# A change to a kernel

A Trainium2 kernel in raw Bass. Each change is traced through the code before it is run; then its result is given, and at the end why.

## The inputs

From the reference program:

~~~python
D_MODEL = 1024
BATCH = 1
SEQ = 512
DEPTH = 2
N_A = DEPTH // 2
N_B = DEPTH - N_A
H_A = 4
DK_A = D_MODEL // H_A
DV_A = 2 * DK_A
WIDTH_A = H_A * DV_A
CHUNK = 128
ROPE_BASE_A = 10000.0
H_B = 16
QK_NOPE = 128
QK_ROPE = 64
V_HEAD = 128
Q_LORA = 768
KV_LORA = 512
WIDTH_B = H_B * V_HEAD
Q_BLOCK = 128
ROPE_BASE_B = 10000.0
IN_A = H_A * DK_A * 2 + WIDTH_A + WIDTH_A
IN_B = Q_LORA + WIDTH_B
DEEPNORM_ALPHA = (2.0 * DEPTH) ** 0.25
DEEPNORM_BETA = (8.0 * DEPTH) ** -0.25
DEPTH_2 = 1
MIX_WIDTH = D_MODEL
POOL_WIDTH = MIX_WIDTH // 2
POOL_WINDOWS = (2, 4, 8, 16)
N_POOL_GROUPS = len(POOL_WINDOWS)
POOL_GROUP = POOL_WIDTH // N_POOL_GROUPS
NA_WIDTH = MIX_WIDTH - POOL_WIDTH
NA_HEAD_DIM = 64
NA_HEADS = NA_WIDTH // NA_HEAD_DIM
GRID_W = 64
WIN_ROWS = 8
WIN_COLS = 16
COL_BLOCK = 16
COL_BAND = 2 * WIN_COLS
N_COL_BLOCKS = GRID_W // COL_BLOCK
D_FF = 4 * D_MODEL
IN_WIDTH = POOL_WIDTH + 3 * NA_WIDTH
EPS = 1e-6
_drawn_inputs = setup_inputs
def setup_inputs(seed=0):
    out = dict(first_inputs(seed))
    for name, value in second_inputs(seed + 1).items():
        if name != "x":
            out[name + "_2"] = value
    return out
def setup_inputs(seed=0):
    import zlib
    import numpy as np
    out = dict(_drawn_inputs(seed))
    spreads = {}
    factors = {'b_q_norm': 8.0,
     'kv_norm': 8.0,
     'norm_mix_g_2': 4.723,
     'norm_mlp_g_2': 3.364,
     'final_g_2': 2.868}
    for name, (base, spread) in spreads.items():
        noise = np.random.default_rng([zlib.crc32(name.encode()), seed]).standard_normal(out[name].shape)
        drawn = base * np.exp(spread * noise) if base else spread * noise
        out[name] = __import__('jax').numpy.asarray(drawn.astype(out[name].dtype))
    for name, factor in factors.items():
        out[name] = (out[name] * factor).astype(out[name].dtype)
    return out
~~~

## The kernel

This version passes the check below. Parts that the changes do not touch are left out, as marked.

~~~python
from collections import namedtuple
from contextlib import ExitStack
import numpy as np
import concourse.bass as bass
from concourse import mybir
F32 = mybir.dt.float32
F32R = mybir.dt.float32r
BF16 = mybir.dt.bfloat16
ALU = mybir.AluOpType
ACT = mybir.ActivationFunctionType
AX = mybir.AxisListType.X
P = 128
SEQ = 512
DM = 1024
TT = SEQ // P
KX = DM // P
# ... lines 17 to 19 left out
MASKED = -1e30
HA, DKA, DVA = 4, 256, 512
# ... lines 22 to 25 left out
PAIRS = HB // 2
SCALE_B = float(NOPE + ROPE) ** -0.5
# ... lines 28 to 31 left out
BLK = 16
# ... lines 33 to 35 left out
BAND_START = [min(max(j * BLK - 8, 0), GRID - BAND) for j in range(NBLK)]
# ... lines 37 to 43 left out
PANEL = 2304
PAN = 2048
# ... lines 46 to 50 left out
L0 = M0 + 3 * PAIRS
WO = L0 + 8
UP = WO + 4
END = UP + 16
# ... lines 55 to 64 left out
AO = Seven(2, 0, 0, END, 0, (8, 8, 8, 8), ((0, 1), (2, 3), (4, 5), (6, 7), (0, 1), (2, 3), (6, 7)))
BO = Seven(2, 14, 14, END + 8, 8, (36, 36, 36, 36), ((2, 3), (4, 5), (6, 7), (0, 1), (2, 3), (4, 5), (6, 7)))
# ... lines 67 to 69 left out
GATHERS, COPIES = 16, 4
# ... lines 71 to 78 left out
SPLITS = 9
# ... lines 80 to 86 left out
MORE = 2 * (SPLITS * HA - B0)
# ... lines 88 to 106 left out
def program(nc, t, out):
    with ExitStack() as ctx:
# ... lines 109 to 115 left out
        bank = [ctx.enter_context(nc.psum_tensor(f"bank{i}", [P, 512], F32)) for i in range(8)]
        stage = [sb(f"stage{i}", [P, PANEL]) for i in range(2)]
# ... lines 118 to 264 left out
        w_hi = sem("w_hi")
        w_lo = sem("w_lo")
# ... lines 267 to 277 left out
        xt_t = sem("xt_t")
        xt_hi = sem("xt_hi")
        xt_lo = sem("xt_lo")
        y_done = sem("y_done")
# ... lines 282 to 396 left out
        d_sum = sem("d_sum")
# ... lines 398 to 400 left out
        d_ev = sem("d_ev")
# ... lines 402 to 461 left out
        up_r1, up_s3, up_s2, up_s4 = (hid[:, 16 + 2 * k:18 + 2 * k, :].rearrange("p t (a n) -> p (t a) n", a=2)
# ... lines 463 to 481 left out
        def parts(p):
            if p in APART:
                return whi_a, wlo_a
            i = (p + sum(p > b for b in APART)) % 2
            return whi[i], wlo[i]
# ... lines 487 to 509 left out
        def _(sp):
            def load(p, width=PAN, n=0):
                if p >= 2:
                    sp.wait_ge(w_lo, 2 * n + 2 * (p - 1))
# ... lines 514 to 517 left out
            for c, r in enumerate(FIRST_W):
                sp.dma_start(stage[0][:, r], t["w"][0, :, r]).then_inc(first[c] if c < 4 else a_ld[0], 16)
# ... lines 520 to 547 left out
            def seven_load(st, d):
                f, g = divmod(d, st.dq)
                if d >= 3:
                    sp.wait_ge(d_tlo, 2 * (st.at + d - 2))
                if g == 0 and SUMMED[f] is not None:
                    sp.wait_ge(t_sum, 16 * st.ready[SUMMED[f]])
                sp.dma_start(seven_stage(st, d)[:, 0:PAN], seven_panel(st, f, g)).then_inc(d_ld[(st.at + d) % 3], 16)
# ... lines 555 to 562 left out
            for p in range(B0, M0 - 1):
                if p < B0 + 2:
                    sp.wait_ge(d_tlo, 2 * (AO.at + 13 + p - B0))
# ... lines 566 to 580 left out
            sp.wait_ge(w_lo, 2 * (L0 - 1))
            seven_load(BO, 0)
            store(PAIRS - 2)
            sp.wait_ge(w_lo, 2 * L0)
# ... lines 585 to 598 left out
            for p in range(L0, L0 + 6):
                if p < L0 + 2:
                    sp.wait_ge(d_tlo, 2 * (BO.at + 13 + p - L0))
# ... lines 602 to 621 left out
            def up_load(n):
# ... lines 623 to 626 left out
                elif n < 3:
                    sp.wait_ge(w_lo, 2 * (WO + 2 + n))
# ... lines 629 to 640 left out
            for d in range(7 * DN.dq):
                if d < 3:
                    sp.wait_ge(d_tlo, 2 * (DN.at + d - 2))
# ... lines 644 to 651 left out
        def _(pool):
            def split_lo(p, width=PAN, n=0):
                for s in range(2):
                    pool.wait_ge(w_hi, 2 * n + (MORE + 2 * p + s + 1))
                    r = slice(s * width // 2, (s + 1) * width // 2)
                    hi, lo = parts(p)
                    pool.tensor_tensor(lo[:, r], stage[p % 2][:, r], hi[:, r].bitcast(F32), ALU.subtract
                                       ).then_inc(w_lo, 1)
# ... lines 660 to 664 left out
            def sum_step(st, i, copies, base):
# ... lines 666 to 668 left out
                elif k == 1:
                    add_to_sum(st, 2, g, block_panel(st, 3, g), copies[0], 0)
                elif k == 2:
# ... lines 672 to 678 left out
            def weights_lo(st, d):
                hi, lo = seven_parts(st, d)
                for b in range(2):
                    r = slice(b * PAN // 2, (b + 1) * PAN // 2)
                    pool.wait_ge(d_thi, 2 * (st.at + d) + b + 1)
# ... lines 684 to 696 left out
            for c, r in enumerate(FIRST_W):
                pool.wait_ge(f_hi, c + 1)
                pool.tensor_tensor(wlo[0][:, r], stage[0][:, r], whi[0][:, r].bitcast(F32), ALU.subtract
# ... lines 700 to 703 left out
            for h in range(HA):
                for j in BY_POOL:
                    if h and j != A_B22:
                        head_lo(h, j)
                    if j in (A_B22, A_B11):
                        for i in SUMS_AT.get((h, j), ()):
                            if i < 4:
                                sum_step(AO, i, (4, 8), 0)
                            else:
                                add_to_sum(AO, 1 if i < 6 else 3, i % 2, sum_panel(AO, 0 if i < 6 else 1, i % 2), 8,
                                           4 if i < 6 else 6)
            pool.wait_ge(g_plo, 10 * HA)
            pool.sem_inc(w_lo, 2 * B0 - 10 * HA)
            weights_lo(AO, 0)
            pool.wait_ge(t_sum, 16 * 8)
            pool.wait_ge(w_lo, 2 * (B0 + 1))
# ... lines 720 to 724 left out
            for m in range(3 * PAIRS):
# ... lines 726 to 728 left out
                elif m == 3:
                    up_sum(1, 3)
                if 3 <= m < 11:
                    sum_step(BO, m - 3, (28, 28), 16)
# ... lines 733 to 740 stand in the diff
                pool.wait_ge(w_hi, MORE + 2 * p + s // 2 + 1)
                last = pool.tensor_tensor(lo[:, r], stage[p % 2][:, r], hi[:, r].bitcast(F32), ALU.subtract)
                if s % 2:
                    last.then_inc(w_lo, 1)
# ... lines 745 to 752 left out
            for m in range(12):
                if m == 0:
                    band_lo(1)
                if m in (2, 3):
                    quarter(L0 + 6, 2 * (m - 2))
                    quarter(L0 + 6, 2 * (m - 2) + 1)
                if m == 5:
                    band_lo(2)
                if m in (6, 7):
                    quarter(L0 + 7, 2 * (m - 6))
                    quarter(L0 + 7, 2 * (m - 6) + 1)
# ... lines 764 to 780 left out
        def _(pe):
            def panel(p, nk):
                return [w[:, 0:PANEL // nk * nk if nk == KQ else PAN].rearrange("p (k n) -> p k n", k=nk)
                        for w in parts(p)]
            def need(p, n, nk, k):
                if k in (0, nk // 2):
                    pe.wait_ge(w_lo, 2 * n + (2 * p + 1 + (k > 0)))
            def tiles(p, n, nk, parts, moving, lo, hi, before, signal, ready=None):
                wh, wl = panel(p, nk)
                for m in range(lo, hi):
                    before(m)
                    for k in range(nk):
# ... lines 793 to 795 left out
                        if ready:
                            pe.wait_ge(ready[0], k + 1)
                            pe.matmul(parts[m][:, :], wh[:, k, c], moving[0][:, k, :], start=k == 0, stop=False)
                            pe.matmul(parts[m][:, :], wl[:, k, c], moving[0][:, k, :], start=False, stop=False)
                            pe.wait_ge(ready[1], k + 1)
                            last = pe.matmul(parts[m][:, :], wh[:, k, c], moving[1][:, k, :], start=False,
                                             stop=k == nk - 1)
                            continue
                        last = split_dots(pe, parts[m][:, :], wh[:, k, c], wl[:, k, c],
                                          moving[0][:, k, :], moving[1][:, k, :], k == 0, k == nk - 1)
                    last.then_inc(signal, 1)
            def token_tiles(p, n, nk, k0, dst, start, stop, before, signal):
                wh, wl = panel(p, nk)
# ... lines 809 to 829 left out
            def first_product(src, ready, count, round_, p, signal, turned):
                def half(c, q, k0=0, k1=4):
                    wh, wl = panel(p + c, 4)
                    pe.wait_ge(xt_lo, KX * round_ + 2 * q + c + 1)
# ... lines 834 to 859 left out
            def seven(st, d, blocks, dst=None, c0=0, c1=512, start=False):
# ... lines 861 to 864 left out
                for kk in range(PK):
                    if kk % 2 == 0:
                        pe.wait_ge(d_tlo, 2 * (st.at + d) + kk // 2 + 1)
# ... lines 868 to 874 left out
            def seven_free(n, f, last):
# ... lines 876 to 879 left out
                elif f == 6:
                    pe.wait_ge(d_ev, GATHERS * n + last)
# ... lines 882 to 974 left out
            for k in range(KX):
# ... lines 976 to 978 left out
                pe.wait_ge(xt_hi, k + 1)
# ... lines 980 to 984 left out
                pe.wait_ge(xt_lo, k + 1)
# ... lines 986 to 995 left out
            for d in range(13):
# ... lines 997 to 1007 left out
                seven(AO, d, (0, 1)).then_inc(d_pe, 1)
            seven(AO, 13, (0,)).then_inc(d_end, 1)
            turn_x(xres, n_x, 0, 0)
            seven(AO, 13, (1,)).then_inc(d_pe, 1)
# ... lines 1012 to 1020 left out
            for q in range(TT):
                pe.wait_ge(b_clo, q + 1)
                r = slice(q * P, (q + 1) * P)
                for k in range(KX):
                    if q == 0 and k in (0, 3):
                        pe.wait_ge(w_lo, 2 * (M0 - 1) + 1 + (k > 0))
# ... lines 1027 to 1047 left out
            with pe.Fori(0, PAIRS // 2) as it:
                for s in range(2):
# ... lines 1050 to 1089 left out
                    def turn(e, i):
# ... lines 1091 to 1094 left out
                        at = (q - kt) * P + (256 if kt == 3 else 0)
# ... lines 1096 to 1137 left out
            for d in range(13):
# ... lines 1139 to 1145 left out
                seven(BO, d, (0, 1)).then_inc(d_pe, 1)
            seven(BO, 13, (0,)).then_inc(d_end, 1)
            turn_x(h_tok, r_h, 0, 0)
            seven(BO, 13, (1,)).then_inc(d_pe, 1)
# ... lines 1150 to 1205 left out
            def pairs(i):
# ... lines 1207 to 1209 left out
                elif i == 0:
# ... lines 1211 to 1224 left out
            def turns(m):
                if m >= 2:
                    pe.wait_ge(e_tlo, m - 1)
                elif m == 0:
# ... lines 1229 to 1252 left out
            tiles(L0 + 2, 0, KX, O[0:], (xhi, xlo), 0, 2, nothing, l_u)
# ... lines 1254 to 1298 left out
            for q, j in LAST:
                if q == 3:
                    turn_x(h2_tok, r_h, TT, j)
                for b, kk, c in products(q, j):
# ... lines 1303 to 1306 left out
                    if j == 1 and kk == 1:
                        last.then_inc(y_done, 1)
                if (q, j) == (3, 0):
                    last.then_inc(half_done, 1)
            def up_product(i, f):
# ... lines 1312 to 1318 stand in the diff
                for kk in range(PK):
                    c = slice(512 * c0 + kk * P, 512 * c0 + (kk + 1) * P)
                    last = split_dots(pe, bank[4 * (i % 2) + b][:, half * HALF:(half + 1) * HALF], wh[:, c], wl[:, c],
                                      x_hi[:, kk, :], x_lo[:, kk, :], kk == 0, kk == PK - 1)
                return last
            turn_x(h2_tok, r_h, TT, 2)
            pe.wait_ge(xt_hi, 3 * KX + 8)
            for i in range(UPN):
# ... lines 1327 to 1336 stand in the diff
                    last = up_product(i, f)
                    if f == 5 or k == 6:
                        last.then_inc(u_m, 2 if f == 5 and k == 6 else 1)
            for d in range(7 * DN.dq - 2):
# ... lines 1341 to 1343 left out
                elif g == 0 and f >= 4:
# ... lines 1345 to 1351 left out
            pe.wait_ge(d_ev, GATHERS * 2 + 16)
            seven(DN, d + 1, (1,), bank[0][:, 0:256], 256, 512, True).then_inc(d_end, 1)
        @block.scalar
        def _(act):
            def split_hi(p, used=None, count=0, width=PAN, n=0):
# ... lines 1357 to 1359 left out
                for s in range(2):
                    r = slice(s * width // 2, (s + 1) * width // 2)
                    act.activation(parts(p)[0][:, r], stage[p % 2][:, r], ACT.Copy).then_inc(w_hi, 1)
            def copy(dst, src, signal, scale=1.0):
                act.activation(dst, src, ACT.Copy, scale=scale).then_inc(signal, 1)
            def operand_hi(st, d):
# ... lines 1366 to 1368 left out
                if SUM_OF[f] is not None:
                    act.wait_ge(d_sum, st.sums + (2 * UPN + 8 if st is DN else 0) + st.dq * SUM_OF[f] + g + 1)
                copy(operand_parts(st, d)[0], operand(st, d), d_shi)
            def weights_hi(st, d):
                act.wait_ge(d_ld[(st.at + d) % 3], loads(st.at + d))
# ... lines 1374 to 1382 left out
            def up_hi(n, halves=(0, 1)):
                act.wait_ge(d_ld[(UA + n) % 3], loads(UA + n))
                act.wait_ge(d_sum, 19 if n == 2 else up_sums(n // 2) + n % 2 + 1)
                if n >= 3:
                    act.wait_ge(u_m, n - 2)
                for b in halves:
                    r = up_halves(n)[b]
                    copy(up_set(n)[1][:, r], up_set(n)[0][:, r], d_thi)
# ... lines 1391 to 1398 left out
            def copy_step(h, k):
                if k == 0 and h:
                    act.wait_ge(t_copy, 16 * (4 * h + 1))
                if h < 2:
                    i, g = (0, 2, 1, 3)[2 * h + k // 2], k % 2
                    act.dma_start(sum_panel(AO, i, g), block_panel(AO, (0, 3, 2, 1)[i], g)).then_inc(t_copy, 16)
                elif h == 2:
# ... lines 1406 to 1412 left out
            def norms(y0, ln=None, rms=None, squares_to=None, scratch=None, round_=None, next_panel=None, free=None, done=0,
                      free1=None):
                def deviation(q):
                    act.wait_ge(n_mu, TT * ln + q + 1)
                    act.activation(scratch[:, q % 2, :], xres[:, q, :], ACT.Square, bias=small[:, 0, q:q + 1],
                                   accum_out=small[:, 3, q:q + 1]).then_inc(n_ss, 1)
                    act.wait_ge(n_ss, TT * ln + q + 1)
                    act.activation(small[:, 1, q:q + 1], small[:, 3, q:q + 1], ACT.Sqrt, scale=1.0 / DM,
                                   bias=eps[:, 0:1]).then_inc(n_sd, 1)
                def root_mean_square(q):
# ... lines 1423 to 1426 left out
                    act.activation(small[:, 1, 4 + q:5 + q], small[:, 3, 4 + q:5 + q], ACT.Sqrt, scale=1.0 / DM,
                                   bias=eps[:, 1:2]).then_inc(r_sd, 1)
                def transposed(q, columns=(0, 1)):
                    for c in columns:
                        act.wait_ge(xt_t, KX * (round_ - 1) + 2 * q + c + 1)
                        copy(xhi[:, 4 * c:4 * c + 4, q * P:(q + 1) * P],
                             bank[2 * q + c][:, :].rearrange("p (k n) -> p k n", k=4), xt_hi)
                        if round_ == 3:
                            copy(up_x[:, 4 * c:4 * c + 4, q * P:(q + 1) * P],
                                 bank[2 * q + c][:, :].rearrange("p (k n) -> p k n", k=4), xt_hi)
                def second_hi(q):
                    act.wait_ge(xt_t, KX * (round_ - 1) + 2 * q + 2)
                    copy(xhi[:, 4:8, q * P:(q + 1) * P], bank[2 * q + 1][:, :].rearrange("p (k n) -> p k n", k=4), xt_hi)
                def plain(q):
                    act.wait_ge(xt_t, KX * (round_ - 1) + 2 * q + 1)
                    copy(up_a21[:, :, (q - 2) * P:(q - 1) * P], bank[2 * q][:, :].rearrange("p (k n) -> p k n", k=4), xt_hi)
                def sum_hi(f, src, sums):
                    act.wait_ge(d_sum, 19 + sums)
                    copy(up_operand(f)[0], src, xt_hi)
                if ln is None:
                    root_mean_square(0)
                    root_mean_square(1)
                    transposed(0, (0,))
                    root_mean_square(2)
# ... lines 1451 to 1468 stand in the diff
                    deviation(1)
                    split_hi(next_panel, free, done - 1)
                    transposed(0)
# ... lines 1472 to 1477 left out
                else:
                    deviation(0)
                    root_mean_square(0)
                    deviation(1)
                    split_hi(next_panel, free, done - 1)
# ... lines 1483 to 1490 stand in the diff
                    root_mean_square(3)
                    transposed(3)
            xt_view = xres[:, :, :].rearrange("p t (a n) -> p (t a) n", a=2)
            for c, x in enumerate(FIRST_X[0:3]):
                act.dma_start(xt_view[:, x, :], t["xT"][:, x, :]).then_inc(xt_ld[c], 16)
            for c, r in enumerate(FIRST_W):
                act.wait_ge(first[c] if c < 4 else a_ld[0], 16)
                copy(whi[0][:, r], stage[0][:, r], f_hi)
                act.wait_ge(xt_ld[c], 16)
                for k in range(FIRST_X[c].start, FIRST_X[c].stop):
                    copy(xhi[:, k, :], xt_view[:, k, :], xt_hi)
# ... lines 1502 to 1516 left out
            def head(h):
# ... lines 1518 to 1553 left out
                if h == HA - 1:
                    act.wait_ge(a_ot, 4 * h)
                    operand_hi(AO, 0)
                    operand_hi(AO, 1)
# ... lines 1558 to 1561 left out
                def tanh(q):
# ... lines 1563 to 1566 left out
                    act.activation(W[q % 2][:, :], gate[:, q, :], ACT.Tanh, scale=0.5).then_inc(a_th, 1)
                if h + 1 < HA:
                    head_hi(h + 1, AQ, (a_ld[0], 32 * h + 48), (a_m, 7 * h + 6))
                else:
                    act.wait_ge(a_m, 7 * h + 6)
                    weights_hi(AO, 0)
# ... lines 1573 to 1580 left out
                else:
                    act.wait_ge(a_m, 7 * HA)
                    weights_hi(AO, 1)
                    operand_hi(AO, 2)
                    weights_hi(AO, 2)
# ... lines 1586 to 1597 left out
            act.dma_start(rows[:, :, :], t["ln"][0]).then_inc(aux["rows"], 16)
# ... lines 1599 to 1642 left out
            def pairs(it, last=False):
                for s in range(2):
# ... lines 1645 to 1670 left out
                    def exps(e):
                        for i, q in enumerate(Q_ORDER):
                            w = (q + 1) * P
                            at = q * (q + 1) // 2 * P
# ... lines 1675 to 1682 left out
                    def tanh(m):
                        act.wait_ge(m_g, c(2, m + 3))
                        act.wait_ge(m_st[m], 32 * it + (16 * s + 16))
                        act.activation(gt[:, m, :], bank[0][:, :], ACT.Tanh, scale=0.5).then_inc(m_th, 1)
# ... lines 1687 to 1711 left out
            for d in range(2, 14):
# ... lines 1713 to 1716 left out
                if d == 7:
                    act.wait_ge(m_og, 2 * PAIRS + 2)
                    act.dma_start(rows2[:, :, :], t["ln"][1]).then_inc(aux["rows2"], 16)
                    act.dma_start(grow[:, :], t["grow"][0]).then_inc(aux["grow"], 16)
            act.activation(eps[:, 3:4], eps[:, 1:2], ACT.Sqrt)
            norms(TT, ln=1, rms=0, squares_to=h_tok, scratch=mixT[:, 0:4, :].rearrange("p (t a) n -> p t (a n)", a=2),
                  round_=2, next_panel=L0, free=d_pe, free1=d_pe, done=BO.at + 13)
# ... lines 1724 to 1789 left out
            def row_hi(p, s):
# ... lines 1791 to 1796 left out
                act.activation(parts(p)[0][:, r], stage[p % 2][:, r], ACT.Copy).then_inc(w_hi, 1)
# ... lines 1798 to 1812 left out
            for i in range(NS + 3):
                if i < NS:
# ... lines 1815 to 1817 left out
                    for e in range(2):
                        act.activation(nt[:, i % 3, e, :], bank[4 + i % 2][:, e * 256:(e + 1) * 256], ACT.Exp,
                                       scale=-1.0, bias=nsm[:, i % 3, 0, e:e + 1],
# ... lines 1821 to 1885 left out
            def hidden(i):
                act.wait_ge(u_r, i + 1)
                for h in range(2):
                    act.activation(hid[:, UPN * h + i, :], eight[:, 2 * h:2 * h + 2, :].rearrange("p a n -> p (a n)"),
                                   ACT.Relu, scale=1.0 - 2 * h).then_inc(u_s, 1)
# ... lines 1891 to 1893 left out
            for i in range(1, UPN):
# ... lines 1895 to 1900 left out
                up_hi(2 * i + 1)
# ... lines 1902 to 1905 left out
            for d in range(7 * DN.dq):
# ... lines 1907 to 1909 left out
                elif f == 4:
# ... lines 1911 to 1915 left out
                elif d == 2:
                    hidden(UPN - 1)
            squares = hid[:, 0:2 * TT, :].rearrange("p (t a) n -> p t (a n)", a=2)
            def scale_of(q, count):
# ... lines 1920 to 1923 left out
                act.activation(small[:, 1, 4 + q:5 + q], small[:, 3, 4 + q:5 + q], ACT.Sqrt, scale=1.0 / DM,
# ... lines 1925 to 1931 left out
            act.wait_ge(d_ev, GATHERS * 2 + 12)
# ... lines 1933 to 1940 left out
            act.activation(small[:, 1, 0:1], small[:, 3, 2:3], ACT.Sqrt, scale=1.0 / DM,
# ... lines 1942 to 1947 left out
        def _(dve):
            own = Own(dve, dv)
            def lo_of(dst, src, hi, signal):
                dve.tensor_tensor(dst, src, hi.bitcast(F32), ALU.subtract).then_inc(signal, 1)
            def lo_scaled(dst, src, scale, hi, signal):
                dve.scalar_tensor_tensor(out=dst, in0=src, scalar=scale, in1=hi.bitcast(F32), op0=ALU.mult,
                                         op1=ALU.subtract).then_inc(signal, 1)
            def combine(st, d):
# ... lines 1956 to 1961 left out
                elif f == 2:
                    ins = dve.tensor_tensor(a21, a22, a21, ALU.subtract)
                elif f == 3:
                    ins = dve.tensor_tensor(x, x, a22, ALU.add)
                elif f == 5:
# ... lines 1967 to 1969 left out
                ins.then_inc(d_sum, 1)
            def operand_lo(st, d):
                hi, lo = operand_parts(st, d)
                dve.wait_ge(d_shi, st.op + d + 1)
                lo_of(lo, operand(st, d), hi, d_slo)
            def weights_lo(st, d):
                dve.wait_ge(d_tlo, 2 * (st.at + d))
                hi, lo = seven_parts(st, d)
                for b in range(2):
                    r = slice(b * PAN // 2, (b + 1) * PAN // 2)
                    dve.wait_ge(d_thi, 2 * (st.at + d) + b + 1)
                    lo_of(lo[:, r], seven_stage(st, d)[:, r], hi[:, r], d_tlo)
            def remainders(st, d):
                operand_lo(st, d)
                for b in range(2):
                    r = slice(b * PAN // 2, (b + 1) * PAN // 2)
                    dve.wait_ge(d_thi, 2 * (st.at + d) + b + 1)
                    lo_of(seven_parts(st, d)[1][:, r], seven_stage(st, d)[:, r], seven_parts(st, d)[0][:, r], d_tlo)
                    if b == 0 and d + 1 < 7 * st.dq:
                        combine(st, d + 1)
            def gathers(st, n, d):
                wide = st is DN
                dq, x, y = st.dq, kept(st)[:, 0], kept(st)[:, 1]
                def onto(q, c, src, op, first=False, last=False):
# ... lines 1994 to 1996 left out
                    elif last:
# ... lines 1998 to 2002 left out
                    ins.then_inc(d_ev, 1)
                def done(f):
                    dve.wait_ge(d_pe, st.op + dq * (f + 1))
# ... lines 2006 to 2012 stand in the diff
                        onto(2 + a, 1, product(2, a), SUB, first=True)
                if d == at[1]:
                    for a in range(2):
                        onto(a, 1, product(2, a), SUB, first=True)
                if d == at[2]:
                    done(3)
                    dve.wait_ge(d_x, COPIES * n + 4)
                    for a in range(2):
                        dve.tensor_tensor(x[:, a, :], x[:, a, :], product(3, a), SUB).then_inc(d_ev, 1)
                if d == at[3]:
                    dve.wait_ge(d_ev, GATHERS * n + 6)
                    for a in range(2):
                        onto(a, 1, x[:, a, :], SUB)
                if d == at[4]:
                    for a in range(2):
                        dve.tensor_tensor(y[:, a, :], y[:, a, :], x[:, a, :], ADD).then_inc(d_ev, 1)
                if d == at[5]:
                    dve.wait_ge(d_ev, GATHERS * n + 10)
                    for a in range(2):
                        onto(2 + a, 1, y[:, a, :], SUB, last=True)
                if d == at[6]:
                    done(4)
                    onto(0, 0, product(4, 0), ADD, first=True, last=True)
                if d == at[7]:
                    for a in range(2):
                        onto(2 + a, 0, y[:, a, :], ADD, first=True)
                if d == at[8]:
                    onto(1, 0, product(4, 1), ADD, first=True, last=True)
            def up_t2(i):
                dve.wait_ge(d_ld[(UA + 2 * i) % 3], loads(UA + 2 * i))
                x = up_set(2 * i)[0]
                dve.tensor_tensor(x[:, 1536:2048], x[:, 0:512], x[:, 512:1024], ADD).then_inc(d_sum, 1)
            def up_t4(i):
                if i == 0:
                    dve.wait_ge(w_lo, 2 * (WO + 3))
                dve.wait_ge(d_sum, up_sums(i) + 1)
                x, y = up_set(2 * i)[0], up_set(2 * i + 1)[0]
                dve.tensor_tensor(y[:, 1024:1536], x[:, 1536:2048], x[:, 1024:1536], ADD).then_inc(d_sum, 1)
            def up_lo(n, halves=(0, 1)):
                for b in halves:
                    r = up_halves(n)[b]
                    dve.wait_ge(d_thi, 2 * (UA + n) + b + 1)
# ... lines 2055 to 2069 stand in the diff
                            if c == 0:
                                own.mark(dve.tensor_tensor(xres[:, q, w], xres[:, q, w], y, ALU.add))
                            else:
                                own.settle()
                                dve.tensor_tensor(xres[:, q, w], xres[:, q, w], y, ALU.add).then_inc(n_x, 1)
# ... lines 2075 to 2081 stand in the diff
                        dve.wait_ge(d_end, ln + 1)
                    elif q == 3:
                        dve.wait_ge(d_pe, st.op + 14)
                    w = slice(c * 512, (c + 1) * 512)
                    own.mark(dve.scalar_tensor_tensor(out=xres[:, q, w], in0=xres[:, q, w], scalar=1.0,
                                                      in1=bank[st.banks[f][q % 2]][:, :], op0=ALU.mult,
                                                      op1=SUB if f == 5 else ADD, accum_out=mv[:, q, c:c + 1]))
                    own.settle()
                    dve.tensor_scalar(small[:, 0, q:q + 1], mv[:, q, 0:1], mv[:, q, 1:2], -1.0 / DM, ALU.add,
                                      ALU.mult).then_inc(n_mu, 1)
                def centre(q):
                    dve.wait_ge(n_mu, TT * ln + q + 1)
# ... lines 2094 to 2096 left out
                def shift(q):
                    dve.wait_ge(n_sd, TT * ln + q + 1)
# ... lines 2099 to 2101 left out
                                             in1=gb[:, 1, :], op0=ALU.mult, op1=ALU.add).then_inc(n_x, 1)
                def scale(q):
                    dve.wait_ge(r_sd, TT * rms + q + 1)
                    own.mark(dve.reciprocal(small[:, 2, 4 + q:5 + q], small[:, 1, 4 + q:5 + q]))
# ... lines 2106 to 2114 stand in the diff
                def second_lo(q):
                    dve.wait_ge(xt_hi, 3 * KX + (9, 11)[q - 2])
                    lo_of(xlo[:, 4:8, q * P:(q + 1) * P], bank[2 * q + 1][:, :].rearrange("p (k n) -> p k n", k=4),
                          xhi[:, 4:8, q * P:(q + 1) * P], xt_lo)
                def sum_lo(f, src, count):
                    dve.wait_ge(xt_hi, 3 * KX + count)
                    hi, lo = up_operand(f)
                    lo_of(lo, src, hi, xt_lo)
                def block_sum(dst, q, a, b, op, done=0):
                    dve.wait_ge(xt_t, 2 * KX + 2 * q + 2)
                    if done:
                        dve.wait_ge(d_sum, 19 + done)
                    dve.tensor_tensor(dst[:, :, (q - 2) * P:(q - 1) * P], a, b, op).then_inc(d_sum, 1)
# ... lines 2128 to 2139 stand in the diff
                    gather(1)
                    scale(0)
                    scale(1)
                    gather(2)
# ... lines 2144 to 2159 stand in the diff
                    dve.wait_ge(d_sum, 19 + 6)
                    dve.tensor_tensor(up_s4, up_s2, up_x[:, 4:8, :], SUB).then_inc(d_sum, 2)
                    sum_lo(1, up_s3, 15)
# ... lines 2163 to 2165 left out
                elif rms is None:
                    gather(0)
                    centre(0)
                    shift(0)
# ... lines 2170 to 2180 stand in the diff
                    shift(3)
                    transposed(2)
                    transposed(3)
                else:
                    gather(0)
                    centre(0)
# ... lines 2187 to 2202 stand in the diff
                    centre(3)
                    shift(3)
                    transposed(2)
                    scale(3)
# ... lines 2207 to 2216 left out
            for k in range(KX):
                dve.wait_ge(xt_hi, k + 1)
                lo_of(xlo[:, k, :], xt_view[:, k, :], xhi[:, k, :], xt_lo)
# ... lines 2220 to 2235 left out
            def rope_lo(h, a):
                for m in range(2):
                    dve.wait_ge(a_qkhi, 4 * h + (2 * a + m + 1))
                    lo_of(qk_lo[:, 2 * a + m, :], work[:, 2 * m, :], qk_hi[:, 2 * a + m, :], a_qklo)
            def head_lo(h, j, b):
# ... lines 2241 to 2243 left out
                lo_of(lo[:, r], a_staged(h, j)[:, r], hi[:, r], g_dlo)
            def operand_sum(i):
                s1, s3, s2, s4 = [x.rearrange("p t (a n) -> p (t a) n", a=2) for x in (
# ... lines 2247 to 2250 left out
                to, x, y, op = ((s1, a21, a22, ALU.add), (s2, s1, a11, ALU.subtract), (s3, a11, a21, ALU.subtract),
                                (s4, a12, s2, ALU.subtract))[i - 1]
                dve.tensor_tensor(to, x, y, op).then_inc(vs_s, 1)
            def operand_sum_lo(n):
# ... lines 2255 to 2258 left out
                lo_of(to[:, 1], src.rearrange("p t (a n) -> p (t a) n", a=2), to[:, 0], vs_l)
# ... lines 2260 to 2264 left out
            def head(h):
                s0, s1, s2 = a_stage[2], a_stage[1], a_stage[0]
# ... lines 2267 to 2270 left out
                def v_low(q, src):
                    dve.wait_ge(a_vhi, 4 * h + q + 1)
                    lo_of(v_lo[:, q, :], src, v_hi[:, q, :], a_vlo)
# ... lines 2274 to 2277 left out
                def t3():
                    dve.wait_ge(a_ld[0], 32 * h + 32)
                    dve.tensor_tensor(s1, s2, s1, ALU.subtract).then_inc(g_sum, 1)
                def scores_lo():
                    for i, kt in enumerate(S_ORDER):
                        w = SEQ - kt * P
                        dve.wait_ge(a_shi, 4 * h + i + 1)
                        lo_of(s_lo[:, KT_AT[kt]:KT_AT[kt] + w], work[:, kt, 0:w],
                              s_hi[:, KT_AT[kt]:KT_AT[kt] + w], a_slo)
                def plain_lo(j):
                    dve.wait_ge(g_plo, 10 * h + 2 * BY_POOL[j])
                    hi, lo = a_parts(h, j)
                    for b in range(2):
                        r = slice(b * PAN // 2, (b + 1) * PAN // 2)
                        dve.wait_ge(g_hi, 2 * (SPLITS * h + j) + b + 1)
                        lo_of(lo[:, r], a_staged(h, j)[:, r], hi[:, r], g_plo)
# ... lines 2294 to 2328 left out
                dve.tensor_tensor(s0, s2, s0, ALU.subtract).then_inc(g_sum, 1)
# ... lines 2330 to 2344 left out
                if h == HA - 1:
                    operand_lo(AO, 0)
                    operand_lo(AO, 1)
# ... lines 2348 to 2377 left out
                if h == HA - 1:
                    combine(AO, 2)
                    weights_lo(AO, 1)
# ... lines 2381 to 2397 left out
            dve.wait_ge(d_slo, AO.at + 2)
            dve.wait_ge(d_tlo, 2 * (AO.at + 2))
            for d in range(2, 13):
                if d == 4:
                    dve.wait_ge(a_ot, 4 * HA)
                    dve.wait_ge(aux["x"], 16)
                gathers(AO, 0, d)
# ... lines 2405 to 2411 stand in the diff
            lo_of(wkr_lo[:, :], wkr[:, :], wkr_hi[:, :], b_wl)
            dve.wait_ge(b_css, TT)
            dve.tensor_scalar(small[:, 0, 0:TT], small[:, 3, 0:TT], 1.0 / KVLORA, RMS_EPS, ALU.mult, ALU.add
# ... lines 2415 to 2451 left out
            for e in range(2):
                f, other = (slice(ROPE * x, ROPE * x + ROPE) for x in (e, 1 - e))
                lo_of(kr_lo[f, e, :], rtmp[f, 0, :], kr_hi[f, :], b_krlo)
                dve.memset(kr_lo[other, e, :].bitcast(F32), 0.0).then_inc(b_krlo, 1)
            dve.wait_ge(b_krlo, 4)
            def pairs(it, last=False):
                for s in range(2):
# ... lines 2459 to 2463 left out
                    lo_of(qn_lo[:, 0, :], bank[4][:, :], qn_hi[:, 0, :], m_qlo)
                    for e in range(2):
                        f, other = (slice(ROPE * x, ROPE * x + ROPE) for x in (e, 1 - e))
                        dve.wait_ge(m_qhi, c(4, e + 2))
                        lo_of(qr[other, e, :], rtmp[f, 0, :], qr[f, e, :], m_qlo)
                    dve.wait_ge(m_qhi, c(4, 4))
                    lo_of(qn_lo[:, 1, :], bank[5][:, :], qn_hi[:, 1, :], m_qlo)
                    for m in range(2):
                        dve.wait_ge(m_kvhi, c(4, m + 1))
                        lo_of(kn_lo[:, m, :], bank[m][:, :], kn_hi[:, m, :], m_kvlo)
                    for m in range(2):
                        dve.wait_ge(m_kvhi, c(4, m + 3))
                        lo_of(vb_lo[:, 2 * m:2 * m + 2, :].rearrange("p t n -> p (t n)"), bank[2 + m][:, :],
                              vb_hi[:, 2 * m:2 * m + 2, :].rearrange("p t n -> p (t n)"), m_kvlo)
                    def softmax(e):
                        for i, q in enumerate(Q_ORDER):
# ... lines 2480 to 2487 left out
                            dve.tensor_tensor_reduce(bank[4 + q][:, 0:w], bank[4 + q][:, 0:w], added,
                                                     scale=-SCALE_B, scalar=-MASKED, op0=ALU.add, op1=ALU.min,
                                                     accum_out=sm[:, 1, x:x + 1]).then_inc(m_nb, 1)
                        for i, q in enumerate(Q_ORDER):
                            x = 4 * e + q
                            at, w = q * (q + 1) // 2 * P, (q + 1) * P
# ... lines 2494 to 2496 left out
                            dve.tensor_scalar(prob[:, at:at + w], prob[:, at:at + w], sm[:, 3, x:x + 1], 0.5,
                                              ALU.mult, ALU.mult).then_inc(m_p, 1)
                    def turned(e, b):
                        r = slice((0, 512, 896)[b], (512, 896, 1280)[b])
                        dve.wait_ge(m_pthi, c(6, 3 * e + b + 1))
                        lo_of(pt_lo[:, r], bank[1 + e + b][:, 0:r.stop - r.start], pt_hi[:, r], m_ptlo)
# ... lines 2503 to 2605 left out
            def row_lo(p, s):
                (hi, lo), r = parts(p), slice(s * PAN // 4, (s + 1) * PAN // 4)
                dve.wait_ge(w_hi, MORE + 2 * p + s // 2 + 1)
                last = dve.tensor_tensor(lo[:, r], stage[p % 2][:, r], hi[:, r].bitcast(F32), ALU.subtract)
                if s % 2:
                    last.then_inc(w_lo, 1)
# ... lines 2612 to 2619 left out
            for i in range(NS + 2):
                if i < NS:
                    hp, j = steps[i]
                    at = BAND_START[j] - BLK * j + 16
# ... lines 2624 to 2743 left out
def kernel(**inputs):
# ... lines 2745 to 2776 left out
    both = np.concatenate([b22, b21], 2).reshape(8, 2, P, 1024).transpose(0, 2, 1, 3).reshape(8, P, PAN)
# ... lines 2778 to 2781 left out
    at = 0
# ... lines 2783 to 2842 left out
~~~

## The check

Each version is built for the chip and then run in the instruction-level simulator with its race detector on. The run must end, and the outputs must be finite and agree with the reference within bounds. A version can fail by a data race, a semaphore race, a deadlock, NaN or inf, wrong values, a read of memory that it has not written, or a refusal by the build. The simulator fills memory that was never written with NaN and refuses most reads of bytes that still belong to an earlier tile.

## Change 1, to the kernel above

~~~diff
--- before.py
+++ after.py
@@ -733,8 +733,8 @@
                 elif 11 <= m < 23:
                     sum_step(DN, m - 11, (36, 44), 24)
             weights_lo(BO, 0)
-            pool.wait_ge(w_lo, 2 * (L0 + 1))
-            for p in range(L0 + 1, L0 + 6):
+            pool.wait_ge(w_lo, 2 * (L0 + 2))
+            for p in range(L0 + 2, L0 + 6):
                 split_lo(p)
             def quarter(p, s):
                 (hi, lo), r = parts(p), slice(s * PAN // 4, (s + 1) * PAN // 4)
@@ -1312,7 +1312,7 @@
                 n, c0 = (2 * i + 1, UP_ROW[1].index(f)) if f in UP_ROW[1] else (2 * i, UP_ROW[0].index(f))
                 pe.wait_ge(d_tlo, 2 * (UA + n) + (1 if (i, f) == (1, 4) else 2))
                 if i == 0:
-                    pe.wait_ge(xt_lo, 3 * KX + {4: 4, 0: 4, 6: 6, 3: 7, 2: 8, 1: 9, 5: 10}[f])
+                    pe.wait_ge(xt_lo, 3 * KX + {4: 3, 0: 4, 6: 6, 3: 7, 2: 8, 1: 9, 5: 10}[f])
                 b, half = UP_BANK[f]
                 wh, wl = up_set(n)[1:]
                 x_hi, x_lo = up_operand(f)
@@ -1327,10 +1327,10 @@
                 if i >= 2:
                     pe.wait_ge(u_r, i - 1)
                 for k, f in enumerate(UP_TURN if i else UP_FIRST):
-                    if i == 0 and k == 1:
+                    if i == 0 and k == 2:
                         turn_x(h2_tok, r_h, TT, 3)
-                    elif i == 0 and k == 3:
                         pe.wait_ge(d_sum, 20)
+                        pe.wait_ge(xt_hi, 3 * KX + 10)
                         up_product(1, 4)
                     if (i, f) == (1, 4):
                         continue
@@ -1451,18 +1451,18 @@
                     transposed(0, (1,))
                     act.wait_ge(half_done, 6)
                     up_hi(1)
-                    transposed(1)
+                    transposed(1, (1, 0))
                     root_mean_square(3)
+                    act.wait_ge(y_done, 2 * TT)
+                    up_hi(2, (0,))
                     second_hi(2)
                     plain(2)
-                    act.wait_ge(y_done, 2 * TT)
-                    up_hi(2, (0,))
                     second_hi(3)
                     plain(3)
-                    up_hi(2, (1,))
-                    sum_hi(3, up_s2, 4)
+                    sum_hi(3, up_s2, 5)
                     sum_hi(2, up_r1, 6)
                     sum_hi(1, up_s3, 6)
+                    up_hi(2, (1,))
                     sum_hi(5, up_s4, 8)
                 elif rms is None:
                     deviation(0)
@@ -1483,8 +1483,8 @@
                     transposed(0)
                     root_mean_square(1)
                     split_hi(next_panel + 1, free1, done)
+                    transposed(1)
                     deviation(2)
-                    transposed(1)
                     root_mean_square(2)
                     deviation(3)
                     transposed(2)
@@ -2006,7 +2006,7 @@
                 def product(f, a):
                     return bank[st.banks[f][a]][:, :]
                 at = ((14, 15, 18, 19, 20, 21, 22, 23, 23) if wide else
-                      (8, 9, 10, 11, 11, 12, 12, 14, 13))
+                      (8, 9, 10, 11, 11, 12, 12, 12, 13))
                 if d == at[0]:
                     done(2)
                     for a in range(2):
@@ -2055,15 +2055,14 @@
                     x, hi, lo = up_set(n)
                     lo_of(lo[:, r], x[:, r], hi[:, r], d_tlo)
             def norms(ln=None, rms=None, gb=None, centred=None, result=None, round_=None, panel=None):
-                def panel_lo():
-                    hi, lo = parts(panel)
-                    for s in range(2):
-                        r = slice(s * PAN // 2, (s + 1) * PAN // 2)
-                        dve.wait_ge(w_hi, MORE + 2 * panel + s + 1)
-                        lo_of(lo[:, r], stage[panel % 2][:, r], hi[:, r], w_lo)
-                def gather(q):
+                def panel_lo(p, s):
+                    hi, lo = parts(p)
+                    r = slice(s * PAN // 2, (s + 1) * PAN // 2)
+                    dve.wait_ge(w_hi, MORE + 2 * p + s + 1)
+                    lo_of(lo[:, r], stage[p % 2][:, r], hi[:, r], w_lo)
+                def gather(q, columns=(0, 1)):
                     if ln is None:
-                        for c in range(2):
+                        for c in columns:
                             w = slice(c * 512, (c + 1) * 512)
                             dve.wait_ge(y_done, 2 * q + c + 1)
                             y = bank[2 * q + c][:, :]
@@ -2075,7 +2074,7 @@
                         return
                     st = (AO, BO)[ln]
                     f, c = (5, 1) if q < 2 else (6, 0)
-                    dve.wait_ge(d_ev, GATHERS * ln + (13, 14, 16, 16)[q])
+                    dve.wait_ge(d_ev, GATHERS * ln + (13, 16, 16, 16)[q])
                     if q == 0:
                         dve.wait_ge(d_pe, st.op + 12)
                     elif q == 2:
@@ -2106,9 +2105,10 @@
                     own.settle()
                     dve.scalar_tensor_tensor(out=result[:, q, :], in0=xres[:, q, :], scalar=small[:, 2, 4 + q:5 + q],
                                              in1=grow[:, :], op0=ALU.mult, op1=ALU.mult).then_inc(r_h, 1)
-                def transposed(q):
-                    for c in range(2):
-                        dve.wait_ge(xt_hi, KX * round_ + (2 * q + c + 1 if round_ < 3 else 4 * q + 2 * c + 2))
+                def transposed(q, columns=(0, 1)):
+                    for c in columns:
+                        at = 1 - c if q == 1 and round_ == 3 else c
+                        dve.wait_ge(xt_hi, KX * round_ + (2 * q + c + 1 if round_ < 3 else 4 * q + 2 * at + 2))
                         lo_of(xlo[:, 4 * c:4 * c + 4, q * P:(q + 1) * P],
                               bank[2 * q + c][:, :].rearrange("p (k n) -> p k n", k=4),
                               xhi[:, 4 * c:4 * c + 4, q * P:(q + 1) * P], xt_lo)
@@ -2128,12 +2128,12 @@
                 def turned(q, c):
                     return bank[2 * q + c][:, :].rearrange("p (k n) -> p k n", k=4)
                 def r1(q):
+                    dve.wait_ge(xt_hi, 3 * KX + (10, 12)[q - 2])
                     block_sum(up_r1, q, turned(q, 1), up_a21[:, :, (q - 2) * P:(q - 1) * P], SUB)
                 def s3(q):
-                    dve.wait_ge(xt_hi, 3 * KX + (10, 12)[q - 2])
+                    dve.wait_ge(xt_hi, 3 * KX + 8)
                     block_sum(up_s3, q, up_x[:, 0:4, (q - 2) * P:(q - 1) * P], turned(q, 0), SUB)
                 def s2(q, done):
-                    dve.wait_ge(xt_hi, 3 * KX + (9, 11)[q - 2])
                     block_sum(up_s2, q, turned(q, 1), up_s3[:, :, (q - 2) * P:(q - 1) * P], ADD, done)
                 if ln is None:
                     gather(0)
@@ -2144,16 +2144,18 @@
                     up_t2(1)
                     scale(2)
                     transposed(0)
-                    gather(3)
-                    transposed(1)
+                    gather(3, (0,))
+                    transposed(1, (1,))
+                    gather(3, (1,))
+                    transposed(1, (0,))
+                    s3(2)
+                    s2(2, 1)
                     scale(3)
                     second_lo(2)
-                    s3(2)
-                    s2(2, 1)
+                    r1(2)
+                    s3(3)
+                    s2(3, 4)
                     second_lo(3)
-                    s3(3)
-                    s2(3, 3)
-                    r1(2)
                     r1(3)
                     sum_lo(3, up_s2, 13)
                     sum_lo(2, up_r1, 14)
@@ -2170,11 +2172,13 @@
                     gather(1)
                     centre(1)
                     shift(1)
-                    panel_lo()
-                    transposed(0)
+                    panel_lo(panel, 0)
+                    transposed(0, (0,))
+                    panel_lo(panel, 1)
+                    transposed(0, (1,))
                     gather(2)
+                    transposed(1)
                     centre(2)
-                    transposed(1)
                     shift(2)
                     gather(3)
                     centre(3)
@@ -2187,16 +2191,19 @@
                     shift(0)
                     gathers(BO, 1, 13)
                     gather(1)
+                    scale(0)
                     centre(1)
-                    scale(0)
                     shift(1)
-                    panel_lo()
-                    transposed(0)
+                    panel_lo(panel, 0)
+                    transposed(0, (0,))
+                    panel_lo(panel, 1)
+                    transposed(0, (1,))
                     scale(1)
-                    gathers(BO, 1, 14)
+                    panel_lo(panel + 1, 0)
+                    panel_lo(panel + 1, 1)
                     gather(2)
+                    transposed(1)
                     centre(2)
-                    transposed(1)
                     shift(2)
                     gather(3)
                     scale(2)
@@ -2405,7 +2412,6 @@
                 remainders(AO, d)
             remainders(AO, 13)
             gathers(AO, 0, 13)
-            gathers(AO, 0, 14)
             dve.wait_ge(aux["rows"], 16)
             norms(ln=0, gb=rows, centred=oT[:, 0:8, :].rearrange("p (t a) n -> p t (a n)", a=2), round_=1, panel=B0)
             dve.wait_ge(b_w, 4 + 1)
~~~

### Trace

1. Hunks in order.
- Pool after BO: starts at panel L0+2, waiting `w_lo` 2*(L0+2).
- `up_product`: f=4, i=0 waits `xt_lo` 3*KX+3 instead of +4.
- PE up loop: `turn_x(..., 3)` and `up_product(1, 4)` both at k==2, plus a wait on `xt_hi` 3*KX+10.
- ACT round 3: `transposed(1, (1, 0))`, `up_hi(2)` halves moved, `sum_hi(3)` count 5.
- ACT BO norms: `transposed(1)` before `deviation(2)`.
- `gathers`: at[7] 14→12. Calls with d=14 removed.
- DVE norms: `panel_lo(p, s)`, `gather` and `transposed` by column, `d_ev` threshold of q=1 14→16, waits of `r1`, `s3`, `s2` changed, calls reordered.

2. Panel L0+1. DVE now calls `panel_lo(panel + 1, 0)` and `(…, 1)`, each waiting `w_hi` MORE+2*(L0+1)+s+1 and incrementing `w_lo`. The panels L0 and L0+1 bring it to 2*(L0+2), exactly the new pool threshold, so no panel is written twice. Can DVE hang on that `w_hi`? ACT reaches `split_hi(next_panel + 1, ...)` after `root_mean_square(1)`, which follows DVE's `shift(1)`. The SP load of L0+1 needs `d_tlo` 2*(BO.at+14), given before norms. ACT's `transposed(0)`, ahead of that `split_hi`, needs PE progress past `turn_x(h_tok, r_h, 0, 0)`, for which `scale(0)` is already issued. No cycle. The overwritten `wlo` set is reached through ACT's wait, as it was for the pool.

3. `d_ev` recount per AO/BO round: at[0] 2, at[1] 4, at[2] 6, at[3] 8, at[4] 10, at[5] 12, at[6] 13, at[7] 15, at[8] 16. Block q=1 is finished by `onto(1, 0, product(4, 1), ...)`, now the 16th; `gather(1)` waits 16. Blocks 2 and 3 wait 16, and q=0 waits 13. At[7] reads `y`, settled by the wait for 10 in at[5]. In BO `gather(0)` comes before `gathers(BO, 1, 13)` but needs only 13, issued at d=12; `gather(1)` follows the call. The `onto` body is partly left out.

4. Do the turns overwrite unread products? AO f=4 is in banks 0,1; `turn_x` 0 needs `n_x` from `shift(0)`, after `gathers(AO, 0, 13)`. BO f=4 is in banks 2,3; `turn_x` 1 needs `scale(1)`, after d=13. BO turn 0 goes to banks 0,1, whose f=3 products were consumed at at[2]. All are covered.

5. BO and AO norms order. DVE `transposed(1)` now precedes `centre(2)`. In BO, ACT does `transposed(1)` before `deviation(2)`, and it needs only turn 1, hence `scale(1)`, already issued. `shift(2)` then waits for `deviation(2)`, which needs `n_mu` from `gather(2)`. In the AO branch ACT's middle lines are left out, but `deviation(2)` would be met by `gather(2)`, issued first; `transposed(1)` already preceded `gather(3)`. `scale(0)` before `centre(1)` needs `root_mean_square(0)`, ahead of `deviation(1)` on ACT. The DVE queue therefore advances.

6. Round 3 `xt_hi`, above 3*KX. ACT `transposed(0)` gives 4, then q=1 c=1 gives 5, 6 and c=0 gives 7, 8; `second_hi(2)` 9, `plain(2)` 10, `second_hi(3)` 11, `plain(3)` 12, sums 13 to 16. DVE for q=1: c=1 has `at` 0, threshold 6; c=0 has `at` 1, threshold 8. Both name finished copies.

7. Round 3 `xt_lo`: `transposed(0)` 2, q=1 c=1 is 3, c=0 is 4, `second_lo` 5 and 6, sums 7 to 10. Is 3 enough for f=4? `up_operand` is left out; at 3 the blocks k 4:8 of tokens 0 to 255 are complete, which fits an operand of that quarter. Which bank does it write? (1, 4) goes to bank 4+b, guarded by the first `s3` and `plain(2)`, both readers of bank 4, which fits b=0. Then (0, 4) writes bank 0, released by `transposed(0)`, not bank 2, still being read.

8. Round 3 `d_sum` above 19: `s3(2)` 1, `s2(2)` 2, `r1(2)` 3, `s3(3)` 4, `s2(3)` 5, `r1(3)` 6, `up_s4` 8. `s2(3, 4)` waits for `s3(3)`; `sum_hi(3, up_s2, 5)` waits for `s2(3)`; `r1` and `s3` sums wait 6. Every constant agrees.

9. Split `gather(3)`: column 0 marks, `transposed(1, (1,))` runs between, column 1 settles before its `n_x`. `y_done` 7 covers bank 6 alone while PE may write bank 7; they are different banks. ACT's `transposed(1)` precedes its `y_done` wait, so no cycle. `scale(3)` now follows `s2(2, 1)`; `s3(2)` needs turn 2 only, issued before the PE loop. PE's turn 3 needs `scale(3)`, after products 4 and (by the dictionary's order) 0, which need `xt_lo` 3 and 4. The writers of `d_tlo` for the up panels are left out.

10. Relaxed waits. `s3(2)` reads `up_x[:, 0:4, 0:128]`, complete by 8, and bank 4; `s3(3)` reads `up_x` of q=1 c=0, complete at 8. `s2` reads bank 5 or 7 and `up_s3`, covered by `done`. `r1` reads `up_a21`, covered by 10 and 12. All values are available.

11. Does something lose protection? `s3(2)` no longer follows ACT's `plain(2)` on bank 4, and `s2(2)` no longer follows `second_hi(2)` on bank 5. Both sides only read, so bytes cannot differ. The Trainium skill's page on PSUM, however, says that ScalarE and VectorE reads of one bank and quadrant at the same time collide too. In the likely timing DVE does `s3(2)` and `s2(2)` while ACT is in `root_mean_square(3)` and `up_hi(2, (0,))`, so the reads fall apart; nothing printed orders them. The overwrite is ordered: PE waits `d_sum` 20 for DVE and `xt_hi` 10 for ACT.

12. `up_hi(2, (1,))` after `sum_hi(1)` keeps `d_thi` order and has no `u_m` wait; `sum_hi(5)` depends on DVE's `up_s4` only.

13. Weighing. No counter is off and no cycle shows. The riskiest new access is `up_product(1, 4)` overwriting bank 4, closed by `pe.wait_ge(xt_hi, 3 * KX + 10)` beside `d_sum` 20. The remaining doubt is the unordered read pair of step 11, a possible bank conflict only if the check orders reads against reads. The forecast is a pass, with moderate confidence.

Verdict before the run: it passes the check (chance of passing: 63 in 100).

### Result

The version failed with a data race.

~~~text
PsumBankConflict: PSUM bank conflict (core 0): DVE READ(bank5) and the earlier Activation READ(bank5) both use PSUM bank 5, partitions 0-31, and nothing orders them: the earlier instruction is Activation instruction #874 and engine DVE is only synchronized with Activation instructions through #870.
Prior Instruction I-9285 : ACT Activation wait:S[xt_t]>=22 out=[dt.float32r@xhi_set+2304:[[4096, 128], [512, 4], [1, 128]]] in=[dt.float32@bank5_set:[[512, 128], [1, 512]], 0, 1, 0] func=ActivationFunctionType.Copy  update:S[xt_hi]++1
Current Instruction I-11847 : DVE TensorTensor wait:S[d_sum]>=20 out=[dt.float32@hid_set+10240:[[16384, 128], [256, 4], [1, 128]]] in=[dt.float32@bank5_set:[[512, 128], [1, 512]], dt.float32@hid_set+9216:[[16384, 128], [256, 4], [1, 128]]] op=AluOpType.add  update:S[d_sum]++1
~~~

## Trying a fix

Step 11 found this pair: `second_hi(2)` is Activation #874, and the DVE add waiting `d_sum` 20 is `s2(2, 1)`, both reading bank5. Restoring the `s3` thresholds 10 and 12 orders it and the same slips on banks 4, 6 and 7.

~~~diff
--- before.py
+++ after.py
@@ -2132,5 +2132,5 @@
                     block_sum(up_r1, q, turned(q, 1), up_a21[:, :, (q - 2) * P:(q - 1) * P], SUB)
                 def s3(q):
-                    dve.wait_ge(xt_hi, 3 * KX + 8)
+                    dve.wait_ge(xt_hi, 3 * KX + (10, 12)[q - 2])
                     block_sum(up_s3, q, up_x[:, 0:4, (q - 2) * P:(q - 1) * P], turned(q, 0), SUB)
                 def s2(q, done):
~~~

Each `s3` now follows both ACT reads of its token block, and `s2` follows `s3` on DVE, so all four banks are ordered. The new risk is a cycle: `plain(2)` needs `root_mean_square(3)`, `y_done` 8, the first half of `up_hi(2)` and turn 2, none of which needs `scale(3)`. Turn 3 follows `scale(3)`, and its products need only `xt_lo` 3 and 4. A fault in the later, partly left-out up product remains possible. Chance of passing: 86 in 100.

The patched version passed the check.

The pass confirms that the restored waits order the reported pair, though the patched version was not run on a chip. The patch cures the fault and gives up only the lowered threshold of `s3`; the rest of the change stays. Waits on `d_sum` in `second_hi` and `plain` could mend it with DVE first. The forecast's "need only `xt_lo` 3 and 4" is wrong: `up_product` also waits `pe.wait_ge(d_tlo, ...)`. The calls that raise `d_tlo` for the up panels, and the list `UP_FIRST`, are left out, so the printed lines alone do not rule out a cycle there; the passing run does for this version.

## Why change 1 failed

The rule comes from the race detector's message and from the Trainium skill's PSUM page: two engines on one bank and quadrant must be ordered, reads against reads included.

Before the change, the `xt_hi` waits in `s3` and `s2` kept every such DVE read behind the ACT copy of its bank; `second_lo(2)`, called first, waited too.

A chip is exposed too: where the reads overlap, the page reports `PSUM_COLLISION`, status 1004, and mostly wrong read data. Whether they overlap in time was not run.

The trace in hindsight. Step 11 reached the very pair, `s2(2)` against `second_hi(2)`, and wrote "nothing printed orders them". It leaned on likely timing all the same, and step 13 reduced it to a doubt about whether the check orders reads against reads. It does. The message also names the Activation read as the earlier one, so step 11's guess that `s2(2)` would run before `second_hi(2)` did not hold in the simulator.

Step 11's "Both sides only read, so bytes cannot differ" is false by the page it cites, where colliding readers mostly get wrong data. Step 10 closed the relaxed waits by asking only whether values were available.

The list was also short. `s3(3)` waits 3*KX+8 with 3*KX+10 already behind it from `r1(2)`, while `plain(3)` on bank 6 is copy 12. `s2(3)` on bank 7 had nothing for copy 11 of `second_hi(3)`. These and the bank 4 pair are open in the failing version and reported by no run. In the patched version the 10 and 12 of `s3` order them, and `s2` follows in the DVE queue. Listing the bank read by each `turned(q, c)` beside each ACT copy would have shown all four. The counts of steps 6 and 8 stand.

To carry over. When a wait between two of TensorE, ScalarE and VectorE is lowered, removed or moved later in its queue, list every PSUM bank and 32-partition quadrant that both engines touch and find the semaphore waits that order each pair, two reads included. Available values and likely timing do not close such a pair.
